# A change to a kernel

A Trainium2 kernel in raw Bass. Each change is traced through the code before it is run; then its result is given, and at the end why.

## The inputs

From the reference program:

~~~python
D_MODEL = 1024
BATCH = 1
SEQ = 512
DEPTH = 2
N_MIXERS = 2
N_DIFF_LAYERS = (DEPTH + 1) // 2
N_SWA_LAYERS = DEPTH // 2
DIFF_HEADS = 8
DIFF_HEAD_DIM = D_MODEL // DIFF_HEADS // 2
DIFF_Q_BLOCK = 128
SWA_Q_HEADS = 16
SWA_KV_HEADS = 4
SWA_GROUP = SWA_Q_HEADS // SWA_KV_HEADS
SWA_HEAD_DIM = D_MODEL // SWA_Q_HEADS
WINDOW = 128
SWA_BLOCK = WINDOW
ROPE_DIM = 64
ROPE_THETA = 10000.0
D_FF = 2816
CONV_WIDTH = 3
PLE_DIM = 256
EPS = 1e-6
DEPTH_2 = 1
CONV_CH = D_MODEL // 2
CONV_WIDTH_2 = 31
N_HEADS = 8
HEAD_DIM = 64
ATTN_WIDTH = N_HEADS * HEAD_DIM
D_FF_2 = ((8 * D_MODEL // 3 + 255) // 256) * 256
Q_BLOCK = 128
COL_SIZES = (2 * CONV_CH,
             ATTN_WIDTH,
             ATTN_WIDTH,
             ATTN_WIDTH,
             N_HEADS,
             D_MODEL,
             D_MODEL)
IN_COLS = sum(COL_SIZES)
COL_SPLITS = tuple(int(s) for s in np.cumsum(COL_SIZES)[:-1])
_drawn_inputs = setup_inputs
def setup_inputs(seed=0):
    out = dict(first_inputs(seed))
    for name, value in second_inputs(seed + 1).items():
        if name != "x":
            out[name + "_2"] = value
    return out
def setup_inputs(seed=0):
    import zlib
    import numpy as np
    out = dict(_drawn_inputs(seed))
    spreads = {}
    factors = {'ple_norm': 5.292,
     'swa_sinks': 8.0,
     'ffn_conv_b': 3.106,
     'g_mix_2': 5.589,
     'b_dw_2': 4.161,
     'g_conv_ln_2': 22.287,
     'b_conv_ln_2': 23.206,
     'g_q_2': 8.0,
     'g_k_2': 8.0,
     'g_ffn_2': 10.949}
    for name, (base, spread) in spreads.items():
        noise = np.random.default_rng([zlib.crc32(name.encode()), seed]).standard_normal(out[name].shape)
        drawn = base * np.exp(spread * noise) if base else spread * noise
        out[name] = __import__('jax').numpy.asarray(drawn.astype(out[name].dtype))
    for name, factor in factors.items():
        out[name] = (out[name] * factor).astype(out[name].dtype)
    return out
~~~

## The kernel

This version passes the check below. Parts that the changes do not touch are left out, as marked.

~~~python
from contextlib import ExitStack
import numpy as np
import concourse.bass as bass
from concourse import mybir
ALU = mybir.AluOpType
ACT = mybir.ActivationFunctionType
F32 = mybir.dt.float32
F32R = mybir.dt.float32r
I32 = mybir.dt.int32
AX = mybir.AxisListType.X
P = 128
T = 512
TB = T // P
D = 1024
KC = D // P
FC = 2816 // P
# ... lines 17 to 19 left out
RAWS = 2
BANKS = 7
# ... lines 22 to 27 left out
QSCALE = 64.0 ** -0.5
# ... lines 29 to 97 left out
class Own:
    def __init__(self, eng, sem):
        self.eng, self.sem, self.n = eng, sem, 0
    def step(self, ins):
        ins.then_inc(self.sem, 1)
        self.n = self.n + 1
# ... lines 104 to 119 left out
def tile_of(stage, i, j):
    banks = STAGE_BANKS.get(stage, (0, 1, 2, 3))
    bank = banks[j % len(banks)]
    earlier = sum(banks[t % len(banks)] == bank for t in range(j))
    return bank, BEFORE[stage][bank] + earlier + i
def build(nc, xT, pT, posd, wts, par, con, lamd, outT):
    ctx = ExitStack()
    with ctx:
        def sb(name, shape, dt=F32):
            return ctx.enter_context(nc.sbuf_tensor(name, shape, dt))
        def sem(name):
            return ctx.enter_context(nc.semaphore(name))
        raw = sb("raw", [P, RAWS, D])
# ... lines 133 to 142 stand in the diff
        acc = sb("acc", [P, T])
        sq = sb("sq", [P, 2, T])
        cosT = sb("cosT", [P, T])
# ... lines 146 to 162 left out
        rcol = sb("rcol", [P, TB])
        rootc = sb("rootc", [P, TB])
        hinv = sb("hinv", [P, 2, 2 * TB])
        mixc = sb("mixc", [P, 2 * TB])
# ... lines 167 to 171 left out
        PS = ctx.enter_context(nc.psum_tensor("PS", [P, 8, T], F32))
# ... lines 173 to 180 left out
        def gain(name, col, m):
            if name == "both":
                return gfm[:, bass.ds(m, 1)]
            return par_sb[:, bass.ds(PCOLS[name][0] + col + m, 1)]
# ... lines 185 to 187 left out
        def f32(a):
            return a.bitcast(F32)
# ... lines 190 to 216 left out
        tile_free = [sem(f"tile_free{n}") for n in range(BANKS)]
# ... lines 218 to 221 left out
        trig_ready = sem("trig_ready")
        sq_ready, sq_used = sem("sq_ready"), sem("sq_used")
        acc_clear, array_begun = sem("acc_clear"), sem("array_begun")
# ... lines 225 to 231 stand in the diff
        score_done, max_ready, exp_ready, prob_ready = (
            sem("score_done"), sem("max_ready"), sem("exp_ready"), sem("prob_ready"))
        trans_done, pthi_ready, pt_ready, pv_done, o_ready = (
            sem("trans_done"), sem("pthi_ready"), sem("pt_ready"), sem("pv_done"), sem("o_ready"))
# ... lines 236 to 265 left out
        GAIN = {"attn0": ("attn_norm", 0), "attn1": ("attn_norm", 8), "ffn0": ("ffn_norm", 0),
                "ffn1": ("ffn_norm", 8), "ple0": ("ple_norm", 0), "ple1": ("ple_norm", 8),
                "final": ("both", 0), "ffn2": ("g_ffn", 0)}
        BUF = {"attn0": 0, "ffn0": 1, "ple0": 1, "attn1": 0, "ffn1": 1, "ple1": 1, "final": 0, "ffn2": 0}
        TAPS_A_TILE = 5
# ... lines 271 to 282 stand in the diff
            if kind == 2:
                lo, hi = max(qb - 1, 0), min(qb + 1, TB - 1)
                masks = [(qb - 1 - lo, 1)] * (qb > 0) + [(qb + 1 - lo, 2)] * (qb < TB - 1)
                return lo, hi - lo + 1, masks
            return 0, qb + 1, [(qb, 2)]
        SC0 = {1: 0, 2: 64, 3: 128}
        PB0 = {1: 0, 2: 32, 3: 96}
        GROUP = 2
# ... lines 291 to 293 left out
        def piece(kind, g):
            first = 7 if kind == 1 else 8
            p, r = (g + first) // 4, (g + first) % 4
            t, part, parts = {1: (2 * p - 2 + r // 2, r % 2, 2), 2: (p, r, 4),
                              3: (2 * p + r // 2, r % 2, 2)}[kind]
            return (t, part, parts) if t < NPROJ[kind] and part >= 0 else None
        PROJ = {1: "qk1", 2: "kq2", 3: "qk3"}
        AHEAD = {1: 1, 2: 2, 3: 1}
        HP = {1: 1, 2: 2, 3: 2}
        VALUES = {("v1", 0): (2, 3, 0, 1), ("v1", 1): range(TB), ("v2", 0): range(TB), ("v3", 0): range(TB)}
# ... lines 304 to 318 left out
        def normed_halves(h):
            if h < 2:
                return pthi[:, 4 + h, :], ptlo[:, 4 + h, :]
            return chunks(Bhi[0])[:, h, :], chunks(Blo[0])[:, h, :]
# ... lines 323 to 341 left out
        def keys_of(buf, kind, g):
            v, half = buf.rearrange("p a t -> p (a t)"), g // GROUP % 2
            lo, n = {1: (1024 * half, 4), 2: (1536 * half, 6), 3: (2048 * (1 - half), 4 + 4 * half)}[kind]
            return v[:, lo:lo + n * 2 * P].rearrange("p (r c) -> p r c", c=2 * P)
        def row_of(kind, g, s, k):
            if kind == 1:
                return k
            qb = g % 4
            base = band(kind, qb - qb % 2)[0]
            return (3 if kind == 2 else 2 + 2 * (g // GROUP % 2)) * s + k - base
        def transposed(buf, kind, g, s):
            first, nb, _ = band(kind, g % 4)
            r, c = row_of(kind, g, s, first), g % 2 * P
            return keys_of(buf, kind, g)[:, r:r + nb, c:c + P]
# ... lines 356 to 358 left out
        def _(sp):
# ... lines 360 to 379 left out
            for m in range(KC):
                bank, before = tile_of("down2.2", m // 4, m % 4)
                sp.wait_ge(tile_free[bank], before + 2)
# ... lines 383 to 385 left out
        def _(pool):
            with pool.Fori(0, SLABS // 4) as i:
                for j in range(4):
                    pool.wait_ge(hi_ready, 4 * i + j + 1)
                    for c in (slice(0, D // 2), slice(D // 2, D)):
                        ins = pool.tensor_tensor(wlo[:, j, c], raw[:, j % RAWS, c],
                                                 f32(whi[:, j, c]), ALU.subtract)
                    ins.then_inc(lo_ready, 1)
        @block.tensor
        def _(pe):
            def mm(out, w, x, start, stop):
                return pe.matmul(out, w, x, start=start, stop=stop)
            def mm3(out, ahi, alo, bhi, blo, start, stop):
                mm(out, ahi, bhi, start, False)
                mm(out, ahi, blo, False, False)
                return mm(out, alo, bhi, False, stop)
            def weights(s):
                pe.wait_ge(lo_ready, s + 1)
            def open_tile(stage, i, j):
                bank, before = tile_of(stage, i, j)
                pe.wait_ge(tile_free[bank], before + 1)
# ... lines 407 to 423 left out
            def norm_sum(norm):
                pe.wait_ge(sq_used, KC * (NORMS.index(norm) + 1))
                src, c = (R, TB) if norm == "mix" else (acc, 0)
# ... lines 427 to 429 left out
            def spread_norm(norm):
                pe.wait_ge(rcol_ready, NORMS.index(norm) + 1)
                src = {"mix": mixc[:, 0:TB], "final": mixc[:, TB:2 * TB]}.get(norm, rcol)
# ... lines 433 to 438 left out
            def tiles(stage, n, hi, lo, nk, ready, norm=None, lead=2, late=1,
# ... lines 440 to 442 left out
                outs = []
# ... lines 444 to 524 left out
            def all_values(kind):
                stage = f"v{kind}"
                for t in range(4, 8) if kind == 1 else range(4):
                    bank, before = tile_of(stage, 0, t)
                    pe.wait_ge(tile_free[bank], before + 2)
            def scores(kind, g):
# ... lines 531 to 543 left out
                outs = []
                for s in range(2):
# ... lines 546 to 549 left out
                    if kind == 2 and g == 1 and s == 1:
                        bank, before = tile_of("kq2", 0, 0)
                        pe.wait_ge(tile_free[bank], before + 2)
# ... lines 553 to 555 left out
                    last = mm3(out, qkhi[rows, b, 0, cols], qklo[rows, b, 0, cols],
# ... lines 557 to 559 left out
                    outs.append(out)
                if kind == 1:
                    return
                for s, out in enumerate(outs):
                    rows = slice(64 * s, 64 * s + 64)
                    if kind == 3:
                        h = 2 * j + s
                        mm(out, minusR[rows, h:h + 1].broadcast_to((64, P)), cc[rows, keys], False, False)
                for u in range(2):
                    for s, out in enumerate(outs):
# ... lines 570 to 572 left out
                        blocks = out.rearrange("p (b c) -> p b c", c=P)[:, at[0]:at[-1] + 1:2, :]
                        c = masks[0][1]
                        last = mm(blocks, con[rows, 0, :], con[rows, c:c + len(masks), :], False, u == 1)
                        if u == 1:
                            last.then_inc(score_done, 1)
            def transposes(kind, g):
                nb = band(kind, g % 4)[1]
                if g == 0 and kind == 1:
                    all_values(1)
                for s in range(HP[kind]):
                    n = PB0[kind] + HP[kind] * g + s
                    pe.wait_ge(prob_ready, n + 1)
                    if n >= 2:
                        pe.wait_ge(pt_ready, n - 1)
# ... lines 587 to 591 left out
            def outputs(kind, g):
                j, last_qb = g // 4, g % 4
                heads = HP[kind]
# ... lines 595 to 603 stand in the diff
                    qs = [q for q in (q0, last_qb)
                          if band(kind, q)[0] <= k < band(kind, q)[0] + band(kind, q)[1]]
# ... lines 606 to 620 stand in the diff
                    pe.wait_ge(onorm_ready, h)
                pe.wait_ge(osq_ready, h + 1)
                for q in range(4):
                    c = 4 * h + q
                    last = mm(PS[:, 6, c:c + 1], sq[:, h % 2, q * P:q * P + P], one, True, True)
                last.then_inc(osum_done, 1)
            def spread_factor(h):
# ... lines 628 to 632 left out
                for q in range(4):
                    c = 4 * h + q
                    last = mm(PS[:, spread_bank(h), q * P:q * P + P],
                              epsq[:, c:c + 1].broadcast_to((P, P)), ident, True, True)
                last.then_inc(obc_done, 1)
            def half_tile(stage, m, ks):
# ... lines 639 to 643 left out
                for k in ks:
# ... lines 645 to 647 left out
                    last = mm3(PS[:, tile_of(stage, 0, m)[0], :], whi[:, slot, c], wlo[:, slot, c],
# ... lines 649 to 651 left out
            def attention(kind, norm, begin):
                steps = 4 * PAIRS[kind]
                for t, part, parts in begin:
                    project_qk(PROJ[kind], norm, t, part, parts)
# ... lines 656 to 662 left out
                for g in range(steps):
# ... lines 664 to 666 left out
                    if piece(kind, g) and not late:
                        t, part, parts = piece(kind, g)
                        project_qk(PROJ[kind], norm, t - 2 if kind == 3 else t, part, parts)
# ... lines 670 to 687 left out
                    if piece(kind, g) and late:
                        t, part, parts = piece(kind, g)
# ... lines 690 to 793 left out
            pe.wait_ge(tile_free[6], 3)
# ... lines 795 to 862 left out
        def _(act):
            own = Own(act, act_step)
            def high(s, slot, half):
                act.wait_ge(raw_ready[slot % RAWS], 16 * half + 16)
                act.activation(whi[:, slot, :], raw[:, slot % RAWS, :], ACT.Copy)\
                   .then_inc(hi_ready, 1)
            def used(stage, i, j, more=True):
                s, slot, half = slab_of(stage, i, j)
                act.wait_ge(slab_done, s + 1)
                if more:
                    high(s + RING, slot, half + RING // RAWS)
            def replaced(stage, j):
                s, slot, half = slab_of(stage, 0, j)
                high(s + RING, slot, half + RING // RAWS)
            def freed(stage, i, j):
                bank, before = tile_of(stage, i, j)
                act.wait_ge(tile_free[bank], before + 2)
            def square_and_high(norm, m, slot):
                n = NORMS.index(norm)
                c = KC * n + m
                if norm in GAIN:
                    name, col = GAIN[norm]
                    act.activation(chunks(Bhi[BUF[norm]])[:, m, :], X[:, m, :], ACT.Copy,
                                   scale=gain(name, col, m)).then_inc(xhi_ready, 1)
# ... lines 887 to 889 left out
            def root(norm):
                n = NORMS.index(norm)
                act.wait_ge(ss_done, n + 1)
                act.activation(rootc[:, :], PS[:, 7, 0:TB], ACT.Sqrt, scale=1.0 / D, bias=eps[:, 0:1])\
# ... lines 894 to 913 left out
            def values(stage, halves, slabs, width):
                for hf in halves:
                    for q in range(slabs):
                        if (stage, hf) == ("v1", 0) and q == slabs - 1:
                            used(stage, 0, q, False)
                        elif hf or (stage == "v3" and q >= 2):
# ... lines 920 to 938 stand in the diff
                if n >= 2:
                    act.wait_ge(rope_ready, n - 1)
                for to, of in ((0, 32), (32, 0), (64, 96), (96, 64)):
                    last = act.activation(swap[to:to + 32, n % 2, :], PS[of:of + 32, bank, :], ACT.Copy)
                last.then_inc(swap_ready, 1)
            def q_high(n, b, which):
                act.wait_ge(rope_ready, n + 1)
                act.activation(qkhi[:, b, which, :], qraw[:, n % 2, :], ACT.Copy,
                               scale=(QSCALE, 1.0)[which]).then_inc(qhi_ready, 1)
            def exps(kind, g):
                for s in range(2):
                    n = SC0[kind] + 2 * g + s
                    nb = band(kind, g % 4)[1]
                    act.wait_ge(max_ready, n + 1)
                    if g >= 2:
                        act.wait_ge(trans_done, PB0[kind] + HP[kind] * (g - 2)
                                    + (s + 1 if HP[kind] == 2 else 1))
# ... lines 956 to 965 left out
            def prob_high(kind, g):
                blocks = band(kind, g % 4)[1]
                for s in range(HP[kind]):
                    n = PB0[kind] + HP[kind] * g + s
# ... lines 970 to 978 stand in the diff
                   .then_inc(o_ready, 1)
            def output_square(h):
# ... lines 981 to 987 left out
            def normed_high(h):
                act.wait_ge(onorm_ready, h + 1)
                act.activation(normed_halves(h)[0], OA[:, h, :], ACT.Copy, scale=gs[:, 0:1])\
# ... lines 991 to 1038 left out
            def output_high(src, c):
                hi = pthi[:, c, :] if src is OA3 else chunks(Bhi[0])[:, c, :]
                act.wait_ge(o_ready, (OP0[3] if src is OA3 else OP0[2]) + c + 1)
                act.activation(hi, src[:, c, :], ACT.Copy).then_inc(ohi_ready, 1)
            def feed_forward(l, last=False):
                root(f"ffn{l}")
                n0 = l * FC
                for p, n in enumerate(PARTS):
                    stage = f"up{l}.{p}"
                    def body(i):
                        for pair in range(2):
# ... lines 1050 to 1058 left out
                            if l < 2:
                                act.wait_ge(conv_done, 2 * (n0 + q) + 1)
                                src = cv
                            else:
                                freed(stage, i, 2 * pair)
                                src = us
                            act.activation(us[:, 2 * pair, :] if l < 2 else cv[:, 2 * pair, :],
                                           src[:, 2 * pair, :], ACT.Silu).then_inc(silu_ready, 1)
                            act.wait_ge(act_ready, n0 + q + 1)
                            act.activation(chunks(Bhi[ABUF[l]])[:, 2 * i + pair, :], av[:, pair, :],
                                           ACT.Copy).then_inc(ahi_ready, 1)
# ... lines 1070 to 1074 left out
            def embedding(l, nxt):
                for q in range(2):
                    for m in range(4):
# ... lines 1078 to 1082 left out
                        act.activation(pp[:, 4 * q + m, :], PS[:, bank, :], ACT.Copy)\
                           .then_inc(tile_free[bank], 1)
# ... lines 1085 to 1097 left out
            def split_p(l):
                act.wait_ge(p_in, 16 * l + 16)
                for k in range(2):
                    act.activation(qkhi[:, 0, k, :], PT[:, k, :], ACT.Copy).then_inc(phi_ready, 1)
# ... lines 1102 to 1115 left out
            for m in range(KC):
                if m % 2 == 0:
                    act.wait_ge(x_in[m // 2], 16)
                act.activation(chunks(Bhi[0])[:, m, :], X[:, m, :], ACT.Copy,
                               scale=gain("attn_norm", 0, m)).then_inc(xhi_ready, 1)
# ... lines 1121 to 1181 left out
            act.activation(wfhi[:, :], cpar("w_f", 0, KC * 8), ACT.Copy).then_inc(phi_ready, 1)
# ... lines 1183 to 1189 left out
            act.activation(mixc[:, :], mixc[:, :], ACT.Sqrt).then_inc(root_ready, 2)
# ... lines 1191 to 1216 left out
            def head_high(t):
                _, b, u = place_of(3, t)
                bank, before = tile_of(*qk3(t))
                act.wait_ge(tile_free[bank], before + 2)
# ... lines 1221 to 1230 left out
            for r in (0, 64):
                ins = act.activation(cc[r:r + 8, :], frow[:, 0, :], ACT.Copy)
            ins.then_inc(cchi_ready, 1)
# ... lines 1234 to 1274 left out
            for c in range(CT):
                act.wait_ge(cn_ready, c + 1)
                own.step(act.activation(cvo[:, c, :], cvo[:, c, :], ACT.Silu,
                                        scale=cpar("g_ln", c), bias=cpar("b_ln", c)))
# ... lines 1279 to 1293 left out
        def _(dve):
            own = Own(dve, dve_step)
            tt, stt, ts = dve.tensor_tensor, dve.scalar_tensor_tensor, dve.tensor_scalar
            def done(stage, i, j):
                dve.wait_ge(slab_done, slab_of(stage, i, j)[0] + 1)
            def scaled(out, stage, i, j):
                bank, _ = tile_of(stage, i, j)
                tt(out, PS[:, bank, :], R[:, :], ALU.mult).then_inc(tile_free[bank], 1)
            def low(norm, m):
                if norm in GAIN:
                    name, col = GAIN[norm]
# ... lines 1305 to 1307 left out
                    stt(chunks(Blo[b])[:, m, :], X[:, m, :], gain(name, col, m),
                        f32(chunks(Bhi[b])[:, m, :]), ALU.mult, ALU.subtract).then_inc(x_split, 1)
# ... lines 1310 to 1320 left out
            def inverse_root(norm):
                dve.wait_ge(root_ready, NORMS.index(norm) + 1)
                dve.reciprocal(rcol[:, :], rootc[:, :]).then_inc(rcol_ready, 1)
# ... lines 1324 to 1336 left out
            def residual(stage, norm):
                if norm:
                    clear_sum()
                def body(i):
                    for j in range(4):
                        m = 4 * i + j
                        done(stage, i, j)
                        bank, before = tile_of(stage, i, j)
                        tt(X[:, m, :], X[:, m, :], PS[:, bank, :], ALU.add)\
                            .then_inc(tile_free[bank], 1)
# ... lines 1347 to 1378 stand in the diff
                dve.wait_ge(swap_ready, n + 1 if n < 2 else n - QT0[2] + 3)
                if n >= 2:
                    dve.wait_ge(q_ready, n - 1)
                    dve.wait_ge(qhi_ready, n - 1)
                tt(qraw[:, b, :], PS[:, bank, :], rC, ALU.mult).then_inc(tile_free[bank], 1)
                own.step(tt(swap[:, b, :], swap[:, b, :], rS, ALU.mult))
                own.wait()
                dve.wait_ge(tile_free[bank], before + 2)
                tt(qraw[:, b, :], qraw[:, b, :], swap[:, b, :], ALU.add).then_inc(rope_ready, 1)
            def rope_sin(t):
                n = t + 2
                done("qk1", 0, t)
                bank, _ = tile_of("qk1", 0, t)
# ... lines 1392 to 1394 left out
            def rope_add(t):
                n, b = t + 2, t % 2
                bank, before = tile_of("qk1", 0, t)
                dve.wait_ge(exchanged[b], 64 * (n // 2))
                tt(qraw[:, b, :], PS[:, bank, :], rC, ALU.mult).then_inc(tile_free[bank], 1)
                dve.wait_ge(tile_free[bank], before + 2)
                tt(qraw[:, b, :], qraw[:, b, :], swap[:, b, :], ALU.subtract).then_inc(rope_ready, 1)
            def q_low(n, b, which):
                dve.wait_ge(qhi_ready, n + 1)
                stt(qklo[:, b, which, :], qraw[:, n % 2, :], (QSCALE, 1.0)[which],
                    f32(qkhi[:, b, which, :]), ALU.mult, ALU.subtract).then_inc(q_ready, 1)
            def maxima(kind, g):
                nb = band(kind, g % 4)[1]
                for s in range(2):
                    n = SC0[kind] + 2 * g + s
                    dve.wait_ge(score_done, n + 1)
                    src, c = PS[:, score_bank(kind, n), 0:nb * P], n % 4
                    if kind == 2:
                        own.step(dve.tensor_reduce(nmax[:, 4 + c:5 + c], src, AX, ALU.max,
                                                   negate=True))
                    else:
                        dve.tensor_reduce(nmax[:, c:c + 1], src, AX, ALU.max, negate=True)\
                            .then_inc(max_ready, 1)
                if kind == 2:
# ... lines 1419 to 1425 left out
                    tt(sdiff[:, c:c + 2], nmax[:, c:c + 2], minus_sinks, ALU.subtract)\
                        .then_inc(sdiff_ready, 1)
            def normalise(kind, g):
                n = SC0[kind] + 2 * g
                nb = band(kind, g % 4)[1]
# ... lines 1431 to 1436 left out
                if kind == 1:
                    own.step(dve.reciprocal(rinv[:, c + 1:c + 2], rsum[:, c + 1:c + 2]))
                    own.wait()
                    own.step(stt(rinv[:, c:c + 1], sum1[:, g:g + 1], lam[:, 5:6], rinv[:, c + 1:c + 2],
                                 ALU.mult, ALU.mult))
                    own.wait()
                    stt(pr[:, b + 1, :], pr[:, b + 1, :], rinv[:, c:c + 1], pr[:, b, :],
                        ALU.mult, ALU.add).then_inc(prob_ready, 1)
                else:
                    own.step(dve.reciprocal(rinv[:, c:c + 2], rsum[:, c:c + 2]))
                    own.wait()
# ... lines 1448 to 1461 stand in the diff
            def normed_low(h):
                dve.wait_ge(ohi_ready, h + 1)
                hi, lo = normed_halves(h)
                stt(lo, OA[:, h, :], gs[:, 0:1], f32(hi), ALU.mult, ALU.subtract).then_inc(o_split, 1)
# ... lines 1466 to 1468 left out
            def output_variance(b):
                c = slice(4 * BATCHES[b][0], 4 * BATCHES[b][1])
                own.step(stt(epsq[:, c], sum1[:, c], EPS, sum1[:, c], ALU.mult, ALU.mult))
                dve.wait_ge(osum_done, BATCHES[b][1])
                own.wait()
                stt(epsq[:, c], PS[:, 6, c], 1.0 / P, epsq[:, c], ALU.mult, ALU.add)\
                    .then_inc(ovar_ready, 1)
            def add_half(stage, m):
# ... lines 1477 to 1480 left out
                bank, _ = tile_of(stage, 0, m)
                tt(X[:, m, :], X[:, m, :], PS[:, bank, :], ALU.add).then_inc(tile_free[bank], 1)
            def output_low(src, c):
                hi, lo = ((pthi[:, c, :], ptlo[:, c, :]) if src is OA3 else
                          (chunks(Bhi[0])[:, c, :], chunks(Blo[0])[:, c, :]))
                dve.wait_ge(ohi_ready, OP0[3 if src is OA3 else 2] + c + 1)
                tt(lo, src[:, c, :], f32(hi), ALU.subtract).then_inc(o_split, 1)
            def attention(kind):
# ... lines 1489 to 1495 left out
                for g in range(steps):
# ... lines 1497 to 1515 left out
                        rope_add(begun)
                    if kind == 3:
# ... lines 1518 to 1524 stand in the diff
                        rope_sin(finished(1, g))
                    if kind == 1:
# ... lines 1527 to 1537 left out
            def feed_forward(l):
                factor(f"ffn{l}")
                n0 = l * FC
                for p, n in enumerate(PARTS):
                    stage = f"up{l}.{p}"
                    def body(i):
                        for pair in range(2):
# ... lines 1545 to 1548 left out
                            if l < 2:
                                for u in range(2):
                                    c, x = cv[:, 2 * pair + u, :], us[:, 2 * pair + u, :]
                                    dve.wait_ge(mid_ready, 2 * (n0 + q) + u + 1)
                                    own.step(stt(c[:, 1:T], x[:, 0:T - 1], conv_w[:, l, 0, u, bass.ds(q, 1)],
                                                 c[:, 1:T], ALU.mult, ALU.add))
                                    own.wait()
                                    stt(c[:, 0:T - 1], x[:, 1:T], conv_w[:, l, 2, u, bass.ds(q, 1)],
                                        c[:, 0:T - 1], ALU.mult, ALU.add).then_inc(conv_done, 1)
                                dve.wait_ge(conv_done, 2 * (n0 + q) + 2)
                            dve.wait_ge(silu_ready, n0 + q + 1)
                            if l < 2:
                                g, v = us[:, 2 * pair, :], cv[:, 2 * pair + 1, :]
                            else:
                                g, v = cv[:, 2 * pair, :], us[:, 2 * pair + 1, :]
                                bank, before = tile_of(stage, i, 2 * pair + 1)
                                dve.wait_ge(tile_free[bank], before + 2)
                            own.wait()
                            tt(av[:, pair, :], g, v, ALU.mult).then_inc(act_ready, 1)
                            dve.wait_ge(ahi_ready, n0 + q + 1)
                            k = 2 * i + pair
                            b = ABUF[l]
                            tt(chunks(Blo[b])[:, k, :], av[:, pair, :], f32(chunks(Bhi[b])[:, k, :]),
                               ALU.subtract).then_inc(act_split, 1)
                            dve.wait_ge(act_split, n0 + q + 1)
                    rounds(n // 2, 4 if l < 2 else 0, body)
                    if p == 0 and l < 2:
                        for k in range(2):
                            dve.wait_ge(phi_ready, 2 * l + k + 1)
                            tt(qklo[:, 0, k, :], PT[:, k, :], f32(qkhi[:, 0, k, :]), ALU.subtract)\
# ... lines 1579 to 1597 left out
            for b in range(BANKS):
                dve.memset(credit[:, b:b + 1], 0.0).then_inc(tile_free[b], 1)
# ... lines 1600 to 1634 left out
            own.step(ts(A[:, 3, :], A[:, 3, :], MAGIC, None, ALU.subtract))
# ... lines 1636 to 1639 left out
            for c in (c1, c2, c3):
                own.step(stt(A[:, 1, :], A[:, 3, :], -c, A[:, 1, :], ALU.mult, ALU.add))
# ... lines 1642 to 1652 left out
            L = AR[:, 4096:4096 + 256].rearrange("p (a b c) -> p a b c", a=2, b=2)
            M = AR[:, 4608:4608 + 128].rearrange("p (a c) -> p a c", a=2)
            own.step(tt(M, L[:, :, 0, :], L[:, :, 1, :], ALU.mult))
# ... lines 1656 to 1662 stand in the diff
            own.step(ts(lam[:, 5:6], lam[:, 4:5], -LAM_INIT, None, ALU.add))
            own.step(ts(gs[:, 0:1], cpar("subln"), 1.0 - LAM_INIT, None, ALU.mult))
            own.step(ts(gs[:, 1:2], cpar("g_q"), QSCALE, None, ALU.mult))
# ... lines 1666 to 1673 left out
            for t in range(2):
                rope("qk1a", t, t)
            for t in range(2):
# ... lines 1677 to 1683 stand in the diff
            output_variance(2)
            invert_output_root(2)
            add_half("o1a", 7)
# ... lines 1687 to 1691 left out
            for m in range(KC + 1):
                if m < KC:
                    add_half("o1b", m)
                if m:
# ... lines 1696 to 1709 stand in the diff
            attention(2)
            output_low(OA, 7)
            residual("o2", "ffn1")
# ... lines 1713 to 1716 left out
            tt(wflo[:, :], cpar("w_f", 0, KC * 8), f32(wfhi[:, :]), ALU.subtract).then_inc(p_split, 1)
# ... lines 1718 to 1724 left out
            def mix_factors():
                dve.wait_ge(ss_done, NORMS.index("mix") + 1)
                own.step(ts(mixc[:, 0:TB], PS[:, 7, TB:2 * TB], 1.0 / D, None, ALU.mult))
                own.step(ts(mixc[:, TB:2 * TB], PS[:, 7, 0:TB], 1.0 / D, EPS, ALU.mult, ALU.add))
                own.wait()
                stt(mixc[:, 0:TB], mixc[:, TB:2 * TB], EPS, mixc[:, 0:TB], ALU.mult, ALU.add)\
                    .then_inc(mixc_ready, 1)
                dve.wait_ge(root_ready, NORMS.index("mix") + 1)
                dve.reciprocal(mixc[:, :], mixc[:, :]).then_inc(rcol_ready, 2)
# ... lines 1734 to 1737 left out
            def final_norm():
                dve.wait_ge(rspread, NORMS.index("mix") + 1)
                for m in range(KC):
                    ins = stt(X[:, m, :], X[:, m, :], cpar("final_norm", m), PS[:, 7, :], ALU.mult, ALU.mult)
                ins.then_inc(r_ready, 1)
            queue = [(c + u, w) for c in (0, 2) for w in range(TAPS) for u in range(2)]
            def taps(n):
                for _ in range(min(n, len(queue))):
                    c, w = queue.pop(0)
                    src = apad[:, c, w:w + T]
# ... lines 1748 to 1750 left out
                    if w == 0:
                        ins = ts(out, src, k, cpar("b_dw", c), ALU.mult, ALU.add)
                    else:
                        dve.wait_ge(dve_tap[c], w)
                        ins = stt(out, src, k, sums, ALU.mult, ALU.add)
                    if w == TAPS - 1:
                        ins.then_inc(taps_done, 1)
                    else:
                        ins.then_inc(dve_tap[c], 1)
            def gate_a(q):
                b = 3 * (q % 2)
                dve.wait_ge(asig_ready, q + 1)
                bank, before = tile_of("a3", 0, 2 * q)
                dve.wait_ge(tile_free[bank], before + 2)
# ... lines 1765 to 1776 left out
            def head_scaled(t):
                done(*qk3(t))
                bank, _ = tile_of(*qk3(t))
# ... lines 1780 to 1785 left out
            own.step(ts(frow[:, 0, :], frow[:, 0, :], cpar("b_forget")[0:8], None, ALU.add))
            own.wait()
            ts(frow[:, 2, :], frow[:, 0, :], 0.0, None, ALU.min).then_inc(f_lin, 1)
# ... lines 1789 to 1795 stand in the diff
            own.step(tt(frow[:, 2, :], frow[:, 2, :], frow[:, 1, :], ALU.subtract))
            own.wait()
            own.step(dve.memset(frow[:, 1, :], 1.0))
# ... lines 1799 to 1805 left out
            def head_norm(t):
                bank, _ = tile_of(*qk3(t))
                dve.wait_ge(hspread, t + 1)
                dve.wait_ge(rope_ready, QT0[3] + t + 1)
                tt(qraw3[:, t % 2, :], qraw3[:, t % 2, :], PS[:, bank, :], ALU.mult)\
                    .then_inc(tile_free[bank], 1)
            def head_low(t):
                _, b, u = place_of(3, t)
                dve.wait_ge(qhi_ready, QT0[3] + t + 1)
                stt(qklo[:, b, u, :], qraw3[:, u, :], gs[:, 1 + u:2 + u], f32(qkhi[:, b, u, :]),
                    ALU.mult, ALU.subtract).then_inc(q_ready, 1)
# ... lines 1817 to 1823 left out
            for r in (32, 96):
                ins = tt(cc[r:r + 8, :], frow[:, 0, :], f32(cc[0:8, :]), ALU.subtract)
            ins.then_inc(cc_ready, 1)
            for t in range(2):
# ... lines 1828 to 1834 stand in the diff
                output_low(OA3, c)
            dve.wait_ge(o_split, 20)
# ... lines 1837 to 1843 left out
            def gate_attention(q):
                done("ao3", 0, q)
                for m in (2 * q, 2 * q + 1):
                    bank, _ = tile_of("ao3", 0, m)
                    tt(G[:, m, :], G[:, m, :], PS[:, bank, :], ALU.mult).then_inc(tile_free[bank], 1)
# ... lines 1849 to 1854 left out
            def join_conv(q):
                done("gc3", 0, JOIN_SLAB["conv", q])
                for u in range(2):
                    m = 2 * q + u
                    dve.wait_ge(sig_ready, 3 * KC + m + 1)
                    bank, before = tile_of("gc3", 0, JOIN_TILE["conv", q] + u)
                    t = join_gate_of(m)
                    tt(t, t, PS[:, bank, :], ALU.mult).then_inc(tile_free[bank], 1)
                    dve.wait_ge(tile_free[bank], before + 2)
                    tt(G[:, m, :], G[:, m, :], t, ALU.add).then_inc(a_ready, 1)
                for u in range(2):
                    m = 2 * q + u
                    dve.wait_ge(chi_ready, CT + m + 1)
                    tt(chunks(Blo[1])[:, m, :], G[:, m, :], f32(chunks(Bhi[1])[:, m, :]), ALU.subtract)\
# ... lines 1869 to 1873 left out
            for c in range(CT):
                stt(cvo[:, c, :], PS[:, 7, :], -1.0 / CONV, cvo[:, c, :], ALU.mult, ALU.add)\
# ... lines 1876 to 1884 left out
            for c in range(CT):
                dve.wait_ge(chi_ready, c + 1)
                tt(qklo[:, c // 2, c % 2, :], cvo[:, c, :], f32(qkhi[:, c // 2, c % 2, :]),
                   ALU.subtract).then_inc(c_split, 1)
# ... lines 1889 to 1897 left out
def slabs_of(inputs):
# ... lines 1899 to 1919 left out
    col = lambda m, base=0: slice(base + m * P, base + m * P + P)
# ... lines 1921 to 1940 left out
    for half in range(2):
# ... lines 1942 to 1980 left out
        lo, hi = PCOLS[name]
# ... lines 1982 to 2026 left out
~~~

## The check

Each version is built for the chip and then run in the instruction-level simulator with its race detector on. The run must end, and the outputs must be finite and agree with the reference within bounds. A version can fail by a data race, a semaphore race, a deadlock, NaN or inf, wrong values, a read of memory that it has not written, or a refusal by the build. The simulator fills memory that was never written with NaN and refuses most reads of bytes that still belong to an earlier tile. The race detector takes semaphore waits and drains, with what follows from them, as order. Queue order serves between TensorE's matmuls and transposes, except in the row-tile case below; on another engine it does not order a compute instruction's write after an earlier compute instruction's read, whatever the distance. It also counts as data races, when nothing orders them, two engines on one PSUM bank and 32-partition quadrant, reads included; two matmuls from different row tiles of one tiling mode into one bank and quadrant; and two Pool instructions in which different Q7 cores both read or both write the same 16 partitions, the cores being counted from each operand's start partition. A wait on an engine's compute instruction covers its earlier compute instructions. Most reads of SBUF or PSUM bytes last written under another tensor's name are refused, padding included.

## Change 1, to the kernel above

~~~diff
--- before.py
+++ after.py
@@ -133,10 +133,13 @@
         whi = sb("whi", [P, RING, D], F32R)
         wlo = sb("wlo", [P, RING, D], F32R)
         X = sb("X", [P, KC, T])
-        Bhi = [sb(f"Bhi{n}", [P, KC * T], F32R) for n in range(2)]
+        Bhi = [sb("Bhi0", [P, KC * T], F32R)]
+        v32 = nc.alloc_sbuf_tensor_at("v32", [P, TB * T], F32, offset=nc.sbuf_base)
+        Bhi.append(sb("Bhi1", [P, KC * T], F32R))
         Blo = [sb(f"Blo{n}", [P, KC * T], F32R) for n in range(2)]
         qkhi = sb("qkhi", [P, 2, 2, T], F32R)
         qklo = sb("qklo", [P, 2, 2, T], F32R)
+        pt32 = nc.alloc_sbuf_tensor_at("pt32", [P, 6, T], F32, offset=nc.sbuf_base)
         pthi = sb("pthi", [P, 6, T], F32R)
         ptlo = sb("ptlo", [P, 6, T], F32R)
         R = sb("R", [P, T])
@@ -225,7 +228,7 @@
         xhi_ready, x_split = sem("xhi_ready"), sem("x_split")
         ss_done, root_ready, r_ready = sem("ss_done"), sem("root_ready"), sem("r_ready")
         rcol_ready, rspread = sem("rcol_ready"), sem("rspread")
-        vhi_ready, pad_ready = sem("vhi_ready"), sem("pad_ready")
+        vhi_ready = sem("vhi_ready")
         sin_ready, exchanged = sem("sin_ready"), [sem(f"exchanged{n}") for n in range(2)]
         swap_ready, rope_ready, qhi_ready, q_ready = (
             sem("swap_ready"), sem("rope_ready"), sem("qhi_ready"), sem("q_ready"))
@@ -271,12 +274,9 @@
         TAPS_A_STEP = (3, 3, 2, 1, 3, 3, 2, 1, 2, 1, 0, 0, 0, 1, 1, 1)
         ABUF = {0: 0, 1: 0, 2: 1}
         PAIRS = {1: 8, 2: 8, 3: 4}
-        def padded(stage, B, src, t):
-            nh = 4 if stage == "v2" else 8
-            v = B[1][:, 0:TB * nh * P].rearrange("p (k n c) -> p k n c", k=TB, n=nh)[:, t]
-            v = v.rearrange("p (n two) c -> p n two c", two=2)
-            s = src.rearrange("p (n two c) -> p n two c", two=2, c=64)
-            return [(v[:, :, u, 64 * u:64 * u + 64], s[:, :, u, :]) for u in range(2)]
+        def values_of(kind, t):
+            width = {2: 256, 3: T}[kind]
+            return v32[:, t * width:t * width + width]
         def band(kind, qb):
             if kind == 1:
                 return 0, TB, []
@@ -595,9 +595,6 @@
                 pe.wait_ge(pt_ready, PB0[kind] + heads * (g + 1))
                 if last_qb == GROUP - 1 and OP0[kind] + j:
                     pe.wait_ge(o_ready, OP0[kind] + j)
-                nh = {1: 8, 2: 4, 3: 8}[kind]
-                vhi = Bhi[1][:, 0:TB * nh * P].rearrange("p (k n c) -> p k n c", k=TB, n=nh)
-                vlo = Blo[1][:, 0:TB * nh * P].rearrange("p (k n c) -> p k n c", k=TB, n=nh)
                 q0 = last_qb - 1
                 spans = []
                 for k in range(TB):
@@ -606,15 +603,20 @@
                     if qs:
                         spans.append((len(qs) == 2, k, qs[0], qs[-1] + 1))
                 spans.sort(reverse=True)
-                work = [(k, a, b, 0) for _, k, a, b in spans]
-                if kind != 1:
-                    work += [(k, a, b, 1) for _, k, a, b in reversed(spans)]
-                for n, (k, a, b, s) in enumerate(work):
-                    head = {1: j, 2: 2 * (j // 4) + s, 3: 2 * j + s}[kind]
-                    r, c = row_of(kind, g, s, k), (a - q0) * P
-                    xs = [keys_of(buf, kind, g)[:, r, c:c + (b - a) * P] for buf in (pthi, ptlo)]
-                    last = mm3(PS[:, 7, a * P:b * P], vhi[:, k, head, :], vlo[:, k, head, :],
-                               xs[0], xs[1], n == 0, n == len(work) - 1)
+                for n, (_, k, a, b) in enumerate(spans):
+                    start, stop, c = n == 0, n == len(spans) - 1, (a - q0) * P
+                    if kind == 1:
+                        vhi, vlo = [v[1][:, :].rearrange("p (k n c) -> p k n c", k=TB, n=8)[:, k, j, :]
+                                    for v in (Bhi, Blo)]
+                        xs = [keys_of(buf, kind, g)[:, row_of(kind, g, 0, k), c:c + (b - a) * P]
+                              for buf in (pthi, ptlo)]
+                        last = mm3(PS[:, 7, a * P:b * P], vhi, vlo, xs[0], xs[1], start, stop)
+                    else:
+                        for s in range(2):
+                            head = (2 * (j // 4) if kind == 2 else 2 * j) + s
+                            x = keys_of(pt32, kind, g)[:, row_of(kind, g, s, k), c:c + (b - a) * P]
+                            last = mm(PS[64 * s:64 * s + 64, 7, a * P:b * P],
+                                      values_of(kind, k)[:, 64 * head:64 * head + 64], x, start, stop)
                 last.then_inc(pv_done, 1)
             def output_sums(h):
                 if h in (4, 6):
@@ -920,19 +922,16 @@
                             used(stage, 0, hf * slabs + q)
                     if hf == 0:
                         act.wait_ge(rcol_ready, 1 + NORMS.index({"v1": "attn0", "v2": "attn1", "v3": "mix"}[stage]))
-                        if stage != "v1":
-                            act.wait_ge(pad_ready, {"v2": 4, "v3": 8}[stage])
                     for t in VALUES[stage, hf]:
                         bank, _ = tile_of(stage, 0, hf * TB + t)
                         if stage == "v1":
-                            outs = [(Bhi[1][:, :].rearrange("p (k n) -> p k n", k=TB)
-                                     [:, t, hf * T:hf * T + T], PS[:, bank, :])]
+                            out = Bhi[1][:, :].rearrange("p (k n) -> p k n", k=TB)[:, t, hf * T:hf * T + T]
+                            act.activation(out, PS[:, bank, :], ACT.Copy, scale=rcol[:, t:t + 1])\
+                               .then_inc(vhi_ready, 1)
                         else:
-                            outs = padded(stage, Bhi, PS[:, bank, 0:width], t)
-                        for out, src in outs:
                             col = (mixc if stage == "v3" else rcol)[:, t:t + 1]
-                            last = act.activation(out, src, ACT.Copy, scale=col)
-                        last.then_inc(vhi_ready, 1)
+                            act.activation(values_of(int(stage[1]), t), PS[:, bank, 0:width], ACT.Copy,
+                                           scale=col).then_inc(tile_free[bank], 1)
             def swap_halves(stage, t, n):
                 used(stage, 0, t, False)
                 bank, _ = tile_of(stage, 0, t)
@@ -970,9 +969,12 @@
                     act.wait_ge(trans_done, n + 1)
                     if g // GROUP >= 2:
                         act.wait_ge(pv_done, PV0[kind] + g // GROUP - 1)
-                    act.activation(transposed(pthi, kind, g, s), PS[:, 2 + n % 2, 0:blocks * P]
-                                   .rearrange("p (k q) -> p k q", k=blocks), ACT.Copy)\
-                       .then_inc(pthi_ready, 1)
+                    src = PS[:, 2 + n % 2, 0:blocks * P].rearrange("p (k q) -> p k q", k=blocks)
+                    if kind == 1:
+                        act.activation(transposed(pthi, kind, g, s), src, ACT.Copy).then_inc(pthi_ready, 1)
+                    else:
+                        act.activation(transposed(pt32, kind, g, s), src, ACT.Copy)\
+                           .then_inc(pt_ready, 1)
             def evacuate(kind, j):
                 act.wait_ge(pv_done, PV0[kind] + (j + 1) * (4 // GROUP))
                 act.activation((OA3 if kind == 3 else OA)[:, j, :], PS[:, 7, :], ACT.Copy)\
@@ -1347,32 +1349,14 @@
                         if norm:
                             low_and_add(norm, m, j % 2)
                 rounds(2, 0, body)
-            def values_low(stage, halves, width):
-                n0 = {"v1": 0, "v2": 2 * TB, "v3": 3 * TB}[stage]
-                for hf in halves:
-                    for n, t in enumerate(VALUES[stage, hf]):
-                        bank, _ = tile_of(stage, 0, hf * TB + t)
-                        dve.wait_ge(vhi_ready, n0 + hf * TB + n + 1)
-                        if stage == "v1":
-                            v = [b[:, :].rearrange("p (k n) -> p k n", k=TB)[:, t, hf * T:hf * T + T]
-                                 for b in (Blo[1], Bhi[1])]
-                            parts = [(v[0], PS[:, bank, :], v[1])]
-                        else:
-                            lo = padded(stage, Blo, PS[:, bank, 0:width], t)
-                            hi = padded(stage, Bhi, PS[:, bank, 0:width], t)
-                            parts = [(a, s, b) for (a, s), (b, _) in zip(lo, hi)]
-                        for q, (out, src, hi) in enumerate(parts):
-                            col = (mixc if stage == "v3" else rcol)[:, t:t + 1]
-                            ins = stt(out, src, col, f32(hi), ALU.mult, ALU.subtract)
-                            if q == 0 and len(parts) == 2:
-                                own.step(ins)
-                        ins.then_inc(tile_free[bank], 1)
-            def zero_padding(stage):
-                nh = 4 if stage == "v2" else 8
-                for b in (Bhi[1], Blo[1]):
-                    v = b[:, 0:TB * nh * P].rearrange("p (k two c) -> p k two c", two=2, c=P)
-                    for u in range(2):
-                        dve.memset(f32(v[:, :, u, 64 - 64 * u:P - 64 * u]), 0.0).then_inc(pad_ready, 1)
+            def values_low(half):
+                for n, t in enumerate(VALUES["v1", half]):
+                    bank, _ = tile_of("v1", 0, half * TB + t)
+                    dve.wait_ge(vhi_ready, half * TB + n + 1)
+                    lo, hi = [b[:, :].rearrange("p (k n) -> p k n", k=TB)[:, t, half * T:half * T + T]
+                              for b in (Blo[1], Bhi[1])]
+                    stt(lo, PS[:, bank, :], rcol[:, t:t + 1], f32(hi), ALU.mult, ALU.subtract)\
+                        .then_inc(tile_free[bank], 1)
             def rope(stage, t, n):
                 bank, before = tile_of(stage, 0, t)
                 b = n % 2
@@ -1448,14 +1432,10 @@
                     for s in range(2):
                         v = pr[:, b + s, 0:nb * P]
                         ts(v, v, rinv[:, c + s:c + s + 1], None, ALU.mult).then_inc(prob_ready, 1)
-            def prob_low(kind, g):
-                blocks = band(kind, g % 4)[1]
-                for s in range(HP[kind]):
-                    n = PB0[kind] + HP[kind] * g + s
-                    dve.wait_ge(pthi_ready, n + 1)
-                    tt(transposed(ptlo, kind, g, s), PS[:, 2 + n % 2, 0:blocks * P]
-                       .rearrange("p (k q) -> p k q", k=blocks), f32(transposed(pthi, kind, g, s)),
-                       ALU.subtract).then_inc(pt_ready, 1)
+            def prob_low(g):
+                dve.wait_ge(pthi_ready, g + 1)
+                tt(transposed(ptlo, 1, g, 0), PS[:, 2 + g % 2, :].rearrange("p (k q) -> p k q", k=TB),
+                   f32(transposed(pthi, 1, g, 0)), ALU.subtract).then_inc(pt_ready, 1)
             def norm_output(h):
                 dve.wait_ge(obc_done, h + 1)
                 tt(OA[:, h, :], OA[:, h, :], PS[:, spread_bank(h), :], ALU.mult).then_inc(onorm_ready, 1)
@@ -1518,7 +1498,8 @@
                         taps(TAPS_A_STEP[g] - 1)
                         if g and halfway is not None:
                             head_norm(halfway)
-                    prob_low(kind, g)
+                    if kind == 1:
+                        prob_low(g)
                     if kind == 3 and halfway is not None:
                         head_low(halfway)
                     if kind == 1 and finished(1, g) is not None:
@@ -1656,7 +1637,7 @@
             own.wait()
             dve.tensor_reduce(lam[:, 0:2], M, AX, ALU.add).then_inc(consts_ready, 1)
             factor("attn0")
-            values_low("v1", (0,), T)
+            values_low(0)
             dve.wait_ge(trig_ready, 3)
             own.step(tt(lam[:, 4:5], lam[:, 3:4], lam[:, 2:3], ALU.subtract))
             own.wait()
@@ -1677,7 +1658,7 @@
                 q_low(t, 0, t)
             maxima(1, 0)
             normalise(1, 0)
-            values_low("v1", (1,), T)
+            values_low(1)
             rope_sin(0)
             attention(1)
             add_half("o1a", 6)
@@ -1696,14 +1677,12 @@
                     low_and_add("ffn0", m - 1, (m - 1) % 2)
             feed_forward(0)
             embedding(0, "attn1")
-            zero_padding("v2")
             factor("attn1")
             rope_tables()
             for t in range(2):
                 rope("kq2a", t, QT0[2] + t)
             for t in range(2):
                 q_low(QT0[2] + t, 0, 1 - t)
-            values_low("v2", (0,), 256)
             maxima(2, 0)
             normalise(2, 0)
             rope("kq2", 0, QT0[2] + 2)
@@ -1789,7 +1768,6 @@
             dve.wait_ge(f_lin, 1)
             final_norm()
             head_scaled(0)
-            zero_padding("v3")
             head_scaled(1)
             taps(4)
             dve.wait_ge(f_exp, 1)
@@ -1828,7 +1806,6 @@
                 head_low(t)
             taps(3)
             head_scaled(2)
-            values_low("v3", (0,), T)
             head_inverse(2)
             attention(3)
             for c in range(4):
~~~

### Trace

1. Hunks in order.
- Allocation: `v32` [P, 2048] F32 at `nc.sbuf_base` before `Bhi1`; `pt32` [P,6,T] F32 at the base before `pthi`.
- Semaphores: `pad_ready` goes.
- `padded` goes, `values_of` comes (width 256 or 512).
- PE `outputs`: kind 1 keeps `mm3`; kinds 2 and 3 issue one fp32 `mm` per head into `PS[64s:64s+64, 7, ...]`.
- ACT `values`: v2/v3 go to `v32` and increment `tile_free[bank]`; the `pad_ready` wait goes.
- ACT `prob_high`: kinds 2 and 3 write `pt32` and increment `pt_ready`.
- DVE: `values_low` handles v1 only, `zero_padding` goes, `prob_low` handles kind 1 only, and the calls are adjusted.

2. Does each alias lie over the intended tensor? `Bhi0` is allocated, then the base is taken, then `Bhi1`. `v32` is 2048 × 4 = 8192 bytes; `Bhi1` is 4096 × 4 = 16384. `pt32` is 3072 × 4 = 12288, the same as `pthi`. The tensors visible before them are multiples of 4 KiB, so alignment padding should not split base from start. If the placed allocation leaves the base alone, no space is added. The Trainium skill does not say how that builder call treats the base; this stays a small build risk.

3. Are the values indices right? Kind 2: t = 0..3 at 0, 256, 512, 768; `head = 2*(j//4)+s` with j in 0..7 gives 0..3, last slice 192:256. Kind 3: width 512, `head = 2*j+s`, j in 0..3 gives 0..7, last slice 448:512, and t=3 ends at 2048. The old padding put head parity u at output partitions 64u. The new one puts s at partitions 64s, the same parity. The indices match.

4. Is the new matmul legal? Stationary [128,64] F32, moving [128, 128 or 256] F32, both SBUF, output 64 partitions starting at 0 or 64. The Trainium skill's TensorE page takes the column tile from the output's start partition, with 0/32/64/96 allowed. K is 128, so there is a single row tile and the row-tile conflict rule does not bite. `sq` against `one` is already an fp32 matmul. No F32/F32R mix occurs, because both new names are F32.

5. Do two starts in bank 7 spoil each other? Kind 2, last_qb=1: band(0) covers k 0,1; band(1) covers k 0,1,2. Sorted spans: (True,1,0,2), (True,0,0,2), (False,2,1,2). At n=0, s=0 starts on partitions 0-63 and s=1 on 64-127. The PSUM page clears bits per bank × written quadrant, so quadrants 0,1 and 2,3 stay apart. Trip n=1 accumulates, and n=2 accumulates on columns 128:256 already written. For last_qb=3, start clears bits of columns 0:256 too but not their data, and nothing accumulates there again. Kind 3, last_qb=1: k=0 is the double span, then k=1; last_qb=3: k=2,1,0 double, then k=3. The first span always covers both blocks. This closes correctly.

6. Are the `pt32` reads written? Kind 2 halves lie at 0:1536 and 1536:3072; `row_of` uses 3s + k - base, at most 5 of six rows. Kind 3: half 0 at 2048:3072 with 2s rows, half 1 at 0:2048 with 4s rows. `transposed(pt32, ...)` writes by the same formulas. Each k,q pair read belongs to that q's band, hence was written under `pt32`. Later `pthi` reads for OA3 follow fresh `pthi` writes in `output_high`.

7. Does PE see `v32` before reading it? Previously DVE incremented `pt_ready` after `values_low`. Now ACT increments it in `prob_high`. In the passing code DVE waited `vhi_ready` before `maxima(2,0)`, and `exps` waits `max_ready`; so ACT must have issued `values("v2")` ahead of `exps(2,0)`, else the old version would lock. The same holds for v3 before `attention(3)`. A wait on the ACT instruction covers its earlier ones, so `pe.wait_ge(pt_ready, PB0[kind] + heads * (g + 1))` closes this.

8. Can `pt_ready` mix increments? DVE makes 32 for kind 1; ACT continues from PB0[2]=32. `outputs(1,31)` makes PE wait 32 before any kind 2 transpose, and ACT's first increment waits `trans_done` 33. At n=32 PE waits 31, at n=33 it waits 32: values already settled. From n=34 (wait 33) the ACT increments serve. Kind 2 has 64 increments, reaching 96 = PB0[3]. Kind 3 adds 32. No rival increments are open at once.

9. `tile_free` for v2/v3 gets one increment from ACT in place of one from DVE, so the counts are unchanged. The next tile in that bank opens on `before + 1`, which orders any later DVE increment after ACT's. `vhi_ready` no longer advances past 8, and the visible waits reach only half*4+n+1 = 8. `pthi_ready` stops at 32, and its visible wait is g+1 ≤ 32. Whether left-out lines wait on either cannot be seen.

10. Overwrites of aliased bytes. ACT writes `v32` over `Bhi1` last read by PE for ple0, and by DVE in `low`. PE waited `x_split`, and ACT's wait on the later slab covers PE's earlier reads. The removed padding wait is not the only cover. `pt32` in kind 2 overwrites `pthi`: ACT waits `trans_done`, behind PE's output-projection reads. Reuse inside attention waits `pv_done`, PV0 + g//2 - 1, that is at g=4 the first output group. After v3, `join_conv` writes `Bhi1` after ACT has evacuated the last head.

11. Did DVE lose knowledge with the `pthi_ready` wait? The Vector queue does not order a write after a read here. `rinv` slots for g are rewritten after `exp_ready`; `exps` waits `trans_done` for g-2, and PE waited `prob_ready` for g-2, so the old read is complete. `rsum` closes by the same chain in reverse. `nmax` and `sdiff` reads at g-2 are over with ACT's exponentials at g-2, which `normalise` awaits. `qklo` rewrites are behind `score_done`, seen in `maxima`; `rope` keeps `q_ready` and `qhi_ready` waits. `head_scaled`'s waits are in left-out lines.

12. PSUM banks 2 and 3: kind 2/3 transposes wait `pt_ready` n-1, now incremented by ACT, the only reader. Bank 7 before `outputs(3)`: DVE's `final_norm` read precedes `prob_ready`, awaited in `transposes`. `own.step` removals leave later counts consistent, since `own.n` moves with the calls.

13. Numerically, full fp32 products replace three-part split products, which should not lose accuracy. Removed zero columns are no longer read by anything printed.

14. Weighing: no certain fault appears. The riskiest access is PE reading `v32`, no longer signalled by DVE; it is closed by the `pt_ready` wait on an ACT instruction behind `values`. Residual risks are the placed allocation, and a DVE write in left-out lines that leaned on the dropped `pthi_ready` wait. The forecast is a pass.

Verdict before the run: it passes the check (chance of passing: 77 in 100).

### Result

The version passed the check. It also gave the right result on a Trainium2 chip.

## Why change 1 passed

A near version failed with a data race:

~~~text
RaceCondition: Single-core race (core 0)
WRITE(v32_49) without proper synchronization with prior op READ(Blo0) which is PE instruction #3367, but this WRITE is only synchronized with PE instructions through #3355.
Prior Instruction I-3722 :  PE Matmult out=[dt.float32@PS_set+512:[[4096, 128], [1, 512]]] in=[dt.float32r@Blo0_set:[[4096, 128], [1, 512]], dt.float32r@whi_set+2048:[[4096, 128], [1, 128]]] start_tensor_calc=False stop_tensor_calc=False tile_size=(128, 128) tile_position=(0, 0) 
[cut]
~~~

From that version to this one:

~~~diff
--- before.py
+++ after.py
@@ -134,6 +134,7 @@
         wlo = sb("wlo", [P, RING, D], F32R)
         X = sb("X", [P, KC, T])
-        Bhi = [sb(f"Bhi{n}", [P, KC * T], F32R) for n in range(2)]
+        Bhi = [sb("Bhi0", [P, KC * T], F32R)]
         v32 = nc.alloc_sbuf_tensor_at("v32", [P, TB * T], F32, offset=nc.sbuf_base)
+        Bhi.append(sb("Bhi1", [P, KC * T], F32R))
         Blo = [sb(f"Blo{n}", [P, KC * T], F32R) for n in range(2)]
         qkhi = sb("qkhi", [P, 2, 2, T], F32R)
~~~

The likeliest place for a break was where `v32` lies. `nc.alloc_sbuf_tensor_at(..., offset=nc.sbuf_base)` puts it under whatever is allocated next. Here that is `Bhi.append(sb("Bhi1", ...))`, so its 8192 bytes cover the first half of `Bhi1`, where the old kernel also kept the values. `"attn1": 0` in `BUF` puts the attention input in buffer 0, while `ffn0`, `ple0`, `ffn1` and `ple1` use buffer 1. While the values live, buffer 1 is free.

In the near version both `Bhi` tensors came first, so the next allocation, and the alias, was `Blo0`. Its first bytes hold low chunk 0 of the normed input. The message shows a `WRITE(v32_49)` ordered only through PE #3355 against PE #3367, a matmul that reads `Blo0` from offset 0. The writer is likely ACT's `values_of` activation and the reader a projection matmul; the message names neither stage. Even with a wait, any later projection would have read overwritten input.

The deciding rule comes from the message: a write needs synchronisation past the last PE read of the same bytes. In the passing version `act.wait_ge(rcol_ready, ...)` follows the norm sum of the finished X, which likely lies behind PE's `ple0` reads of buffer 1; the PE order is partly left out.

The trace in hindsight. Step 10 decided it, by asking who last read `Bhi1`; step 2 placed the alias. On step 10: the printed `join_conv` writes `Blo[1]` and only reads `Bhi[1]`, and the write of `Bhi1` that it waits for through `chi_ready` stands in left-out lines. The steps are not contradicted by the printed code. Recounted: 8192 of 16384 bytes; `pt_ready` 32, then 64 more to 96, then 32 to 128; `vhi_ready` stops at 8. Step 10 never set out that buffer 0 stays live through attention, the point the near version broke.

Step 4's dtype for `one`, step 9's possible further waits, step 10's slab order and `join_conv` cover, and step 11's `head_scaled` waits rested on left-out lines. The pass settles step 2's doubt that the build might refuse the placed allocation. For the simulator it also settles the dropped `pthi_ready` wait. The correct chip run shows right values there, not an ordering proof.

To carry over. When a tensor is placed at the current allocation base, name the tensor allocated next and check that every read of its bytes is over, with a wait behind the last one, before the new name's first write. Moving the line past one allocation changes which buffer it overwrites.
